# A change to a kernel

A Trainium2 kernel in raw Bass. Each change is traced through the code before it is run; then its result is given, and at the end why.

## The inputs

From the reference program:

~~~python
D_MODEL = 1024
BATCH = 1
SEQ = 512
DEPTH = 2
NORM_EPS = 1e-6
ROPE_BASE = 10000.0
RW_HEADS = 4
RW_HEAD_DIM = 64
RW_DIM = RW_HEADS * RW_HEAD_DIM
RW_DECAY_RANK = 32
RW_A_RANK = 32
RW_V_RANK = 32
RW_GATE_RANK = 64
RW_GN_EPS = 64e-5
RW_IN = 3 * RW_DIM + RW_DECAY_RANK + RW_A_RANK + RW_GATE_RANK
RET_HEADS = 4
RET_HEAD_DIM = 64
RET_DIM = RET_HEADS * RET_HEAD_DIM
RET_CHUNK = 128
RET_IN = 4 * RET_DIM
MLA_HEADS = 8
MLA_NOPE = 64
MLA_ROPE = 32
MLA_V = 64
MLA_Q_RANK = 384
MLA_KV_RANK = 256
MLA_DIM = MLA_HEADS * MLA_V
MLA_IN = MLA_Q_RANK + MLA_KV_RANK + MLA_ROPE
ATTN_BLOCK = 128
IN_DIM = RW_IN + RET_IN + MLA_IN
MIX_DIM = RW_DIM + RET_DIM + MLA_DIM
D_FF = -(-(8 * D_MODEL) // (3 * 256)) * 256
N_EVEN = (DEPTH + 1) // 2
N_ODD = DEPTH // 2
RG_WIDTH = D_MODEL
RG_HEADS = 8
RG_HEAD_DIM = RG_WIDTH // RG_HEADS
RG_CONV = 4
RG_C = 8.0
RG_CONV_LEFT = 2
SC_WIDTH = D_MODEL
SC_CONV = 3
SC_CONV_LEFT = 1
EVEN_IN = 2 * RG_WIDTH + 4 * SC_WIDTH
GLA_HEADS = 4
def setup_inputs(seed=0):
    out = dict(first_inputs(seed))
    for name, value in second_inputs(seed + 1).items():
        if name != "x":
            out[name + "_2"] = value
    return out
def setup_inputs(seed=0):
    import zlib
    import numpy as np
    out = dict(_drawn_inputs(seed))
    spreads = {}
    factors = {'rw_gn_b': 3.125,
     'rw_v0': 28.192,
     'mla_q_norm': 3.71,
     'rg_gate_b_2': 8.0,
     'rw_v1': 6.404,
     'rw_v2': 6.641}
    for name, (base, spread) in spreads.items():
        noise = np.random.default_rng([zlib.crc32(name.encode()), seed]).standard_normal(out[name].shape)
        drawn = base * np.exp(spread * noise) if base else spread * noise
        out[name] = jnp.asarray(drawn.astype(out[name].dtype))
    for name, factor in factors.items():
        out[name] = (out[name] * factor).astype(out[name].dtype)
    return out
~~~

## The kernel

This version passes the check below. Parts that the changes do not touch are left out, as marked.

~~~python
from collections import deque
from contextlib import ExitStack
import numpy as np
import concourse.bass as bass
from concourse import mybir
ALU = mybir.AluOpType
ACT = mybir.ActivationFunctionType
F32 = mybir.dt.float32
F32R = mybir.dt.float32r
I32 = mybir.dt.int32
AX_X = mybir.AxisListType.X
P = 128
D = 1024
T = 512
NT = T // P
DT = D // P
# ... lines 17 to 36 left out
GLA_CHUNK = 64
# ... lines 38 to 170 left out
def pack_slabs(x):
# ... lines 172 to 213 left out
    for m in range(DT):
        xa, za, xb, gb, gc, zb = (n * D + m * P for n in range(6))
# ... lines 216 to 282 left out
def two_blocks(nc, x_in, pos_in, slabs_in, par_in, small_in, gates_in, con_in, gain_in, out):
    with ExitStack() as ctx:
# ... lines 285 to 318 left out
        def A(t, n=1):
            return arena[:, t:t + n, :]
# ... lines 321 to 495 left out
        def taken(key):
            _, who, count = book[key]
            return released[who], count
        block = ctx.enter_context(nc.Block())
        @block.tensor
        def _(pe):
# ... lines 502 to 570 left out
            def norm_sum(tag):
                pe.wait_ge(ones_loaded, 16)
                pe.wait_ge(squares_summed, cnt.next(squares_summed))
                gemm(("ss", tag), "act", rows, [cst("ones")], [A(51)[:, 0, :]])
# ... lines 575 to 949 left out
            def norm_sum_both():
                pe.wait_ge(squares_summed, cnt.next(squares_summed))
                gemm(("ss", "even"), "act", rows, [cst("ones")], [A(10)[:, 0, :]])
                gemm(("ss", "final"), "act", rows, [cst("ones")], [A(51)[:, 0, :]])
# ... lines 954 to 973 left out
            for m in range(DT):
                w = split_tiles(split_slab(f"even_out{m}"), 0, 2 * DT)
                split_gemm(("eo", m), "act", [w[k] for k in EVEN_ORDER], [mix[k] for k in EVEN_ORDER],
# ... lines 977 to 982 left out
            gemm(("ss", "even_post"), "act", rows, [cst("ones")] * 2, [A(51)[:, 0, :], A(50)[:, 0, :]], output_squares)
# ... lines 984 to 1005 left out
            def odd_norm_sum():
                pe.wait_ge(odd_squares_summed, 1)
                gemm(("ss", "odd"), "act", rows, [cst("ones")], [A(8)[:, 0, :]])
# ... lines 1009 to 1058 left out
            def gla_scores(hd):
                long, short = (group(("gs", hd, n), "dve") for n in range(2))
                early, late = slice(0, GLA_CHUNK), slice(GLA_CHUNK, P)
                for j in range(NT):
                    js = slice(j * P, (j + 1) * P)
                    ss = slice(j * GLA_CHUNK, (j + 1) * GLA_CHUNK)
# ... lines 1065 to 1068 left out
                    pe.matmul(short[early, ss], keys[1][:, early], queries[1][:, early], start=(j == 0), stop=(j == NT - 1))
                    mm = pe.matmul(short[late, ss], keys[0][:, late], queries[0][:, late], start=(j == 0), stop=(j == NT - 1))
# ... lines 1071 to 1171 left out
        def _(act):
# ... lines 1173 to 1178 left out
            def inverse_root(key, to, n, eps=0):
                act.wait_ge(psum_ready, finished(key))
                b = bank(key)
                f(to, b[:, :], ACT.Ln, bias=epsilon[:, eps:eps + 1], scale=1.0 / n).then_inc(cnt.up(act_done), 1)
                act.wait_ge(cnt.sem, cnt.value)
                f(to, to, ACT.Exp, scale=-0.5).then_inc(cnt.up(act_released), 1)
# ... lines 1185 to 1216 left out
            for l in range(DEPTH):
# ... lines 1218 to 1242 left out
                inverse_root(("ss", ("attn", l)), rstd[:, :], D)
# ... lines 1244 to 1255 left out
                inverse_root(("mqs", l), A(51)[:, 0, :], Q_RANK)
                inverse_root(("mkvs", l), A(52)[:, 0, :], KV_RANK)
# ... lines 1258 to 1348 left out
                for hp in range(2):
                    inverse_root(("rss", l, hp), A(hp)[:, 0, :], 64)
# ... lines 1351 to 1399 left out
                for hp in range(2):
                    inverse_root(("yvar", l, hp), A(51 + hp)[:, 0, :], RW_HD, 1)
# ... lines 1402 to 1411 left out
                inverse_root(("ss", ("ffn", l)), rstd[:, :], D)
# ... lines 1413 to 1429 left out
                        for m in range(DT):
                            prepare(f"down{l}_{m}_0")
                for m in range(DT):
                    prepare(f"down{l}_{m}_1")
                    act.wait_ge(*taken(("down", l, m, 1)))
                    if l == DEPTH - 1:
                        if m >= 2:
                            act.wait_ge(gained_used, cnt.next(gained_used))
                        f(A(8 + m % 2)[:, 0, :], h[:, m, :], ACT.Square, scale=pr("final_norm", m)).then_inc(cnt.up(act_done), 1)
                        square_and_high(m, both_gains[:, m:m + 1], HN_HIGHS[m])
                    else:
                        square_and_high(m, pr(f"attn_norm{l + 1}", m), HN_HIGHS[m])
                act.wait_ge(square_used, cnt.next(square_used))
            prepare("even_xa_za0")
            act.preload_act_table_set(ROOTS)
            inverse_root(("ss", "even"), rstd[:, :], D, 3)
            inverse_root(("ss", "final"), A(28)[:, 0, :], D)
            def recurrence(m):
                for d in range(2):
                    for g in range(2):
                        act.wait_ge(psum_ready, finished(("gate_ri", m, d, g)))
                        b = bank(("gate_ri", m, d, g))
                        if m and d == 0 and g == 0:
                            act.wait_ge(gated_ready, cnt.next(gated_ready))
                        f(A(26 + 2 * d + g)[:, 0, :], b[:, :], ACT.Sigmoid,
                                     bias=pr("gate_b", (d * 2 + g) * DT + m)).then_inc(cnt.up(act_released), 1)
                act.wait_ge(cnt.sem, cnt.value)
                if m == 0:
                    prepare("even_xa_za1")
                for d in range(2):
                    r = A(26 + 2 * d)[:, 0, :]
                    f(A(48 + d)[:, 0, :], r, ACT.Tanh, scale=splus[:, d * DT + m:d * DT + m + 1]).then_inc(cnt.up(act_done), 1)
                    f(rg_a(d), r, ACT.Exp, scale=sp_t[:, 1, d * DT + m:d * DT + m + 1]).then_inc(cnt.up(act_done), 1)
                act.wait_ge(cnt.sem, cnt.value)
                for d in range(2):
                    f(A(26 + 2 * d)[:, 0, :], rg_a(d), ACT.Square).then_inc(cnt.up(conv_padded), 1)
                for d in range(2):
                    act.wait_ge(sqrt_ready, cnt.next(sqrt_ready))
                    f(A(48 + d)[:, 0, :], A(48 + d)[:, 0, :], ACT.Sqrt).then_inc(cnt.up(ebuf_used), 1)
            def gate_silu(m):
                if m >= 2:
                    act.wait_ge(mix_even_ready, cnt.next(mix_even_ready))
                scaled_silu(("za", m), A(21 + m % 2)[:, 0, :])
            def mix_high(k):
                high(EVEN_HIGH[k], A(k)[:, 0, :])
            gate_silu(0)
            for m in range(DT):
                prepare(f"even_xb_gc{m}")
                recurrence(m)
                if m < DT - 1:
                    prepare(f"even_xa_za{m + 1}")
                    prepare(f"even_gb_zb{m}")
                    gate_silu(m + 1)
                    if m:
                        act.wait_ge(silu_used, cnt.next(silu_used))
                    scaled_silu(("zb", m), A(25)[:, 0, :])
            prepare(f"even_gb_zb{DT - 1}")
            act.wait_ge(silu_used, cnt.next(silu_used))
            act.wait_ge(gated_ready, cnt.next(gated_ready))
            for k in EVEN_ORDER[0:7]:
                mix_high(k)
            act.wait_ge(psum_ready, finished(("zb", DT - 1)))
            act.wait_ge(mix_even_ready, cnt.next(mix_even_ready, 2))
            for k in EVEN_ORDER[7:11]:
                mix_high(k)
            scaled_silu(("zb", DT - 1), A(25)[:, 0, :])
            for k in EVEN_ORDER[11:15]:
                mix_high(k)
            prepare("even_out0")
            act.wait_ge(silu_used, cnt.next(silu_used))
            mix_high(EVEN_ORDER[15])
            act.preload_act_table_set(ROOTS)
            def outputs(name, tag, slab_of, base):
                for m in range(DT):
                    prepare(slab_of(m))
                    if m == DT - 1:
                        act.wait_ge(square_used, cnt.next(square_used))
                        act.wait_ge(psum_ready, finished((name, m)))
                        f(A(49 + m % 2)[:, 0, :], bank((name, m))[:, :], ACT.Square).then_inc(cnt.up(last_square_ready), 1)
                        at = slab_index["odd_qk1"]
# ... lines 1510 to 1516 stand in the diff
                    if m >= 2:
                        act.wait_ge(square_used, cnt.next(square_used))
                    act.wait_ge(cnt.sem, cnt.value)
                    f(A(49 + m % 2)[:, 0, :], A(base + m)[:, 0, :], ACT.Square).then_inc(cnt.up(square_ready), 1)
            outputs("eo", "even_post", lambda m: f"even_out{m}", 16)
            for m in range(DT):
                act.wait_ge(residual_ready, cnt.next(residual_ready))
                f(R(HN_HIGHS[m]), h[:, m, :], ACT.Copy, scale=pr("odd_pre", m)).then_inc(cnt.up(high_ready), 1)
                f(A(m)[:, 0, :], h[:, m, :], ACT.Square).then_inc(cnt.up(residual_square_ready), 1)
            slot = slab_index["odd_qk1"] % SLOTS
            f(ring_high[:, slot, SECOND_HALF], ring[:, slot, SECOND_HALF], ACT.Copy).then_inc(cnt.up(slab_high_ready), 1)
            splits.append("odd_qk1")
            prepare("odd_qk2")
            inverse_root(("ss", "odd"), rstd[:, :], D)
            prepare("odd_qk3")
            prepare("odd_lr")
            def gla_logs(hd):
                for d in range(2):
                    act.wait_ge(psum_ready, finished(("gz", hd, d)))
                    z = gla_t(hd, d, 1)
                    f(z, bank(("gz", hd, d))[:, :], ACT.Abs).then_inc(cnt.up(act_done), 1)
                    act.wait_ge(cnt.sem, cnt.value)
                    f(z, z, ACT.Exp, scale=-1.0).then_inc(cnt.up(act_done), 1)
                    act.wait_ge(cnt.sem, cnt.value)
                    f(z, z, ACT.Ln, bias=1.0).then_inc(cnt.up(gla_log_ready), 1)
            def gla_exps(hd):
                for half in range(2):
                    act.wait_ge(psum_ready, finished(("gc", hd, half)))
                    for d in range(2):
                        cum = bank(("gc", hd, half))[:, d * 256:(d + 1) * 256].rearrange("p (j t) -> p j t", t=GLA_CHUNK)
                        end = GLA_CHUNK - 1 if d == 0 else 0
                        f(halves(gla_t(hd, d, 1))[:, :, half, :], cum, ACT.Exp, scale=1 / 16.0).then_inc(cnt.up(act_done), 1)
                        f(halves(gla_t(hd, d, 2))[:, :, half, :], cum, ACT.Exp, scale=-1 / 16.0).then_inc(cnt.up(act_done), 1)
                        filled = cnt.value
                        f(gla_dec[:, hd % 3, d, :].rearrange("p (j s) -> p j s", s=2)[:, :, half], cum[:, :, end],
                          ACT.Exp, scale=1 / 16.0).then_inc(cnt.up(act_released if d else act_done), 1)
                act.wait_ge(act_done, filled)
                for d in range(2):
                    middle = GLA_CHUNK - 1 if d == 0 else GLA_CHUNK
                    f(gla_pair(hd, d)[:, :, middle::P], cst("ones")[:, 0:2 * NT].rearrange("p (a j) -> p a j", a=2),
                      ACT.Copy).then_inc(cnt.up(gla_exps_ready), 1)
            for n in range(4):
                prepare(f"odd_v{n}")
                if 1 <= n <= 2:
                    gla_exps(n - 1)
                if n < 2:
                    gla_logs(n)
                if n == 0:
                    act.wait_ge(rstd_column_ready, cnt.next(rstd_column_ready))
                for jj in range(2):
                    act.wait_ge(psum_ready, finished(("gv", n, jj)))
                    b = bank(("gv", n, jj))
                    dst = A(8 + 4 * jj, 4).rearrange("p (i a) d -> p i (a d)", i=2)
                    for i in range(2):
                        ins = f(dst[:, i, n * 256:(n + 1) * 256], b[:, i * 256:(i + 1) * 256], ACT.Copy,
                                scale=rstd_token[:, 2 * jj + i:2 * jj + i + 1])
                        ins.then_inc(cnt.up(act_released if i else act_done), 1)
            for m in range(8):
                if m < 6:
                    prepare(f"odd_r{m // 2}")
                scaled_silu(("gr", m), A(16 + m)[:, 0, :])
            act.preload_act_table_set(ROOTS)
            def gla_kt(hd):
                for d in range(2):
                    copy_out(("gkt", hd, d), A(GLA_KT + d)[:, 0, :])
            def gla_out(hd):
                if hd >= 2:
                    act.wait_ge(gla_o_used, cnt.next(gla_o_used))
                for eh in range(2):
                    act.wait_ge(psum_ready, finished(("go", hd, eh)))
                    b = bank(("go", hd, eh))
                    f(gla_out_tile(hd, eh), b[:, :], ACT.Copy).then_inc(cnt.up(act_done), 1)
                    f(gla_square_tile(hd, eh), b[:, :], ACT.Square).then_inc(cnt.up(act_released), 1)
            def gla_inverse_root(hd):
                inverse_root(("gss", hd), gla_root_tile(hd), GLA_DV)
            def gla_highs(hd):
                act.wait_ge(gla_mix_ready, cnt.next(gla_mix_ready))
                for m in (2 * hd, 2 * hd + 1):
                    high(16 + m, A(gla_mix(m))[:, 0, :])
            def tokens(j):
                for n in range(2):
                    copy_out(("ht", j, n), token_h(j, n))
            gla_kt(0)
            gla_logs(2)
            tokens(0)
            gla_kt(1)
            gla_exps(2)
# ... lines 1604 to 1624 left out
            for n in range(2):
                for j in range(NT):
# ... lines 1627 to 1630 left out
                    if n == 0:
                        f(out_rstd[:, 0, j:j + 1], out_squares[:, j, 0:1], ACT.Identity, bias=epsilon[:, 0:1],
                          scale=1.0 / D).then_inc(cnt.up(act_done), 1)
                        if j == NT - 1:
                            prepare("odd_out1_0")
                    else:
                        f(out_rstd[:, 1, j:j + 1], out_squares[:, j, 1:2], ACT.Ln, bias=out_rstd[:, 0, j:j + 1],
                          scale=1.0 / D).then_inc(cnt.up(act_done), 1)
# ... lines 1639 to 1641 left out
        def _(dve):
# ... lines 1643 to 1758 left out
            for l in range(DEPTH):
# ... lines 1760 to 1803 left out
                dve.wait_ge(*taken(("ss", ("attn", l))))
# ... lines 1805 to 2054 left out
                dve.wait_ge(*taken(("ss", ("ffn", l))))
# ... lines 2056 to 2089 left out
            dve.wait_ge(*taken(("ss", "even")))
            rstd_squared = A(52)[:, 0, :]
            tt(rstd_squared, rstd[:, :], rstd[:, :], MUL).then_inc(cnt.up(dve_done), 1)
            dve.wait_ge(*taken(("ss", "final")))
# ... lines 2094 to 2116 left out
                    dve.wait_ge(cnt.sem, cnt.value)
                    step = slice(None) if d == 0 else slice(None, None, -1)
                    dve.tensor_tensor_scan(A(50 + d)[:, 0, step], rg_a(d)[:, step], i[:, step], 0.0,
                                                  MUL, ADD).then_inc(cnt.up(gated_ready if d else dve_done), 1)
                dve.wait_ge(gated_ready, m + 1)
                dve.wait_ge(cnt.sem, cnt.value)
                tt(A(50)[:, 0, :], A(50)[:, 0, :], A(51)[:, 0, :], ADD).then_inc(cnt.up(dve_done), 1)
                dve.wait_ge(cnt.sem, cnt.value)
                tt(A(m)[:, 0, :], A(50)[:, 0, :], A(21 + m % 2)[:, 0, :], MUL).then_inc(cnt.up(mix_even_ready), 1)
            def convolved(m):
                ua = A(19 + m % 2)[:, 0, :]
                scaled(("xa", m), xa[:, 2:2 + T])
                scale_bank(("za", m))
                dve.wait_ge(dve_released, taken(("xa", m))[1])
                ts(ua, xa[:, 0:T], pr("conv_w", m), pr("conv_b", m), MUL, ADD).then_inc(cnt.up(dve_done), 1)
                for k in range(1, 4):
                    dve.wait_ge(cnt.sem, cnt.value)
                    stt(ua, xa[:, k:k + T], pr("conv_w", k * DT + m), ua, MUL, ADD).then_inc(cnt.up(conv_ready if k == 3 else dve_done), 1)
            def short_conv_input(m):
                dve.wait_ge(psum_ready, finished(("xb", m)))
                tt(A(23)[:, 0, :], bank(("xb", m))[:, :], rstd_squared, MUL).then_inc(cnt.up(dve_released), 1)
            def short_conv(m):
                c = A(24)[:, 0, :]
                dve.wait_ge(psum_ready, finished(("gc", m)))
                b = bank(("gc", m))
                dve.wait_ge(*taken(("xb", m)))
                tt(xg[:, 1:1 + T], b[:, :], A(23)[:, 0, :], MUL).then_inc(cnt.up(dve_released), 1)
                dve.wait_ge(cnt.sem, cnt.value)
                ts(c, xg[:, 0:T], pr("sc_w", m), None, MUL).then_inc(cnt.up(dve_done), 1)
                for k in range(1, 3):
                    dve.wait_ge(cnt.sem, cnt.value)
                    stt(c, xg[:, k:k + T], pr("sc_w", k * DT + m), c, MUL, ADD).then_inc(cnt.up(dve_done), 1)
                dve.wait_ge(cnt.sem, cnt.value)
            def mix_low(k):
                low(k, A(k)[:, 0, :], EVEN_HIGH[k])
            convolved(0)
            for m in range(DT):
                c, yb = A(24)[:, 0, :], A(DT + m)[:, 0, :]
                prepare(f"even_xb_gc{m}")
                short_conv_input(m)
                if m:
                    gated_inputs(m)
                    short_conv(m)
                else:
                    short_conv(m)
                    gated_inputs(m)
                    prepare("even_xa_za1")
                gated(m)
                if m < DT - 1:
                    prepare(f"even_xa_za{m + 1}")
                    convolved(m + 1)
                prepare(f"even_gb_zb{m}")
                dve.wait_ge(psum_ready, finished(("gb", m)))
                b = bank(("gb", m))
                tt(yb, b[:, :], c, MUL).then_inc(cnt.up(dve_released), 1)
                last = m == DT - 1
                if last:
                    for k in EVEN_ORDER[0:7]:
                        mix_low(k)
                scale_bank(("zb", m))
                dve.wait_ge(*taken(("gb", m)))
                tt(yb, yb, rstd[:, :], MUL).then_inc(cnt.up(dve_done), 1)
                if last:
                    for k in EVEN_ORDER[7:11]:
                        mix_low(k)
                dve.wait_ge(cnt.sem, cnt.value)
                dve.wait_ge(*taken(("zb", m)))
                tt(yb, yb, A(25)[:, 0, :], MUL).then_inc(cnt.up(silu_used), 1)
            for k in EVEN_ORDER[11:15]:
                mix_low(k)
            prepare("even_out0")
            mix_low(EVEN_ORDER[15])
            def post_norm(tag, gain, signal, slab_of, base, pre=None):
                sum_squares(lambda m: prepare(slab_of(m)))
                slot = slab_index["odd_qk1"] % SLOTS
                dve.wait_ge(odd_half_high, 1)
                tt(ring_low[:, slot, FIRST_HALF], ring[:, slot, FIRST_HALF], ring_high[:, slot, FIRST_HALF].bitcast(F32),
                   SUB).then_inc(cnt.up(odd_half_split), 1)
                dve.wait_ge(*taken(("ss", tag)))
                gained = []
# ... lines 2197 to 2203 stand in the diff
                        dve.wait_ge(dve_done, gained[m - 1])
                        tt(h[:, m - 1, :], h[:, m - 1, :], A(base + m - 1)[:, 0, :], ADD).then_inc(cnt.up(signal), 1)
                    if pre and m >= 2:
                        gained_low(m - 2, pr(pre, m - 2), HN_LOWS[m - 2], HN_HIGHS[m - 2])
                dve.wait_ge(slab_high_ready, cnt.next(slab_high_ready))
                tt(ring_low[:, slot, SECOND_HALF], ring[:, slot, SECOND_HALF], ring_high[:, slot, SECOND_HALF].bitcast(F32),
                   SUB).then_inc(cnt.up(slab_split), 1)
                splits.append("odd_qk1")
            post_norm("even_post", "even_post", residual_ready, lambda m: f"even_out{m}", 16, "odd_pre")
            prepare("odd_qk2")
            dve.wait_ge(*taken(("ss", "odd")))
            cp(stat[:, 0, 0:1], stat[:, 1, 0:1]).then_inc(cnt.up(rstd_token_ready), 1)
            for m in range(8):
                dve.wait_ge(psum_ready, finished(("qk", m)))
                stt(A(m)[:, 0, :], bank(("qk", m))[:, :], P ** -0.5 if m < 4 else 1.0, rstd[:, :], MUL,
                    MUL).then_inc(cnt.up(dve_released), 1)
                prepare(f"odd_qk{m // 2}")
            prepare("odd_lr")
            dve.memset(A(24)[GATE_BIAS:GATE_BIAS + 1, 0, :], 1.0).then_inc(cnt.up(gate_ones_ready), 1)
            scaled("lr", A(24)[0:32, 0, :], slice(0, 32))
            norm_columns("odd")
            def gla_log_gates(hd):
                for d in range(2):
                    dve.wait_ge(gla_log_ready, cnt.next(gla_log_ready))
                    stt(gla_t(hd, d, 0), bank(("gz", hd, d))[:, :], 0.0, gla_t(hd, d, 1), MIN, SUB).then_inc(cnt.up(dve_released), 1)
            def gla_decayed(hd):
                for d in range(2):
                    dve.wait_ge(gla_exps_ready, cnt.next(gla_exps_ready))
                    kst, q, k = (gla_t(hd, d, i) for i in range(3))
                    dve.wait_ge(*taken(("qk", 7)))
                    if d == 0:
                        dec = gla_dec[:, hd % 3, :, :].rearrange("p d (j s) -> p d j s", s=2)
                        tt(gla_through[:, hd % 3, :, :], dec[:, :, :, 0], dec[:, :, :, 1], MUL).then_inc(cnt.up(dve_done), 1)
                    tt(k, k, A(4 + hd)[:, 0, :], MUL).then_inc(cnt.up(dve_done), 1)
                    tt(q, q, A(hd)[:, 0, :], MUL).then_inc(cnt.up(dve_done), 1)
                    dve.wait_ge(dve_done, cnt.value - 1)
                    to_end = gla_dec[:, hd % 3, d, 1 - d::2, None].broadcast_to((P, NT, P))
                    ch = lambda ap: ap.rearrange("p (j t) -> p j t", t=P)
                    tt(ch(kst), ch(k), to_end, MUL).then_inc(cnt.up(gla_inputs_ready if d else dve_done), 1)
            def gla_reads(hd):
                for d in range(2):
                    from_start = gla_dec[:, hd % 3, d, d::2, None].broadcast_to((P, NT, P))
                    ch = lambda ap: ap.rearrange("p (j t) -> p j t", t=P)
                    tt(ch(gla_read(hd, d)), ch(gla_t(hd, d, 1)), from_start, MUL).then_inc(cnt.up(gla_reads_ready if d else dve_done), 1)
            def gla_masked(hd):
                f4 = lambda ap: ap.rearrange("p (j t) -> p j t", t=P)
                pt = A(GLA_PT + hd % 2)[:, 0, :]
                within = (A(47)[:, 0, :] if hd == 3 else ring_tile(ring_high_plain, 6))[:, 0:256].rearrange(
                    "p (j t) -> p j t", t=GLA_CHUNK)
                if hd == 0:
                    dve.wait_ge(psum_ready, finished(("gr", 7)))
                for n in range(2):
                    dve.wait_ge(psum_ready, finished(("gs", hd, n)))
                tt(f4(pt), f4(bank(("gs", hd, 0))[:, :]), cst("gla_long")[:, None, :].broadcast_to((P, NT, P)),
                   MUL).then_inc(cnt.up(dve_released), 1)
                tt(within, bank(("gs", hd, 1))[:, 0:256].rearrange("p (j t) -> p j t", t=GLA_CHUNK),
                   cst("gla_short")[:, None, :].broadcast_to((P, NT, GLA_CHUNK)), MUL).then_inc(cnt.up(dve_released), 1)
                dve.wait_ge(cnt.sem, cnt.value)
                for half in range(2):
                    r = slice(GLA_CHUNK * half, GLA_CHUNK * (half + 1))
                    own = halves(pt)[r, :, half, :]
                    tt(own, own, within[r], ADD).then_inc(cnt.up(gla_pt_ready if half else dve_done), 1)
            def gla_states(hd):
                dve.wait_ge(psum_ready, finished(("gkv", hd, 0)))
                both = (flat(35, 3) if hd % 2 else ring_low_plain[:, OUT_SLOT, :])[:, 0:512]
                cp(both, bank(("gkv", hd, 0))[:, :]).then_inc(cnt.up(dve_released), 1)
                for step in range(1, NT - 1):
                    dve.wait_ge(psum_ready, finished(("gkv", hd, step)))
                    dve.wait_ge(cnt.sem, cnt.value)
                    b = bank(("gkv", hd, step))
                    for d in range(2):
                        j = step if d == 0 else NT - 1 - step
                        stt(gla_state(hd, d, step + 1), gla_state(hd, d, step), gla_through[:, hd % 3, d, j:j + 1],
                            b[:, d * 256:(d + 1) * 256], MUL, ADD).then_inc(cnt.up(dve_released if d else dve_done), 1)
            def gla_gated(hd):
                dve.wait_ge(*taken(("gss", hd)))
                for eh in range(2):
                    o = gla_out_tile(hd, eh)
                    stt(o, o, pr("gla_norm", eh), gla_root_tile(hd), MUL, MUL).then_inc(cnt.up(dve_done), 1)
                dve.wait_ge(cnt.sem, cnt.value)
# ... lines 2284 to 2452 left out
def kernel(**inputs):
# ... lines 2454 to 2456 left out
    arrays = {
# ... lines 2458 to 2464 left out
        "gain_in": np.ascontiguousarray(np.broadcast_to(x["odd_norm_post_2"][0], (P, D))),
# ... lines 2466 to 2468 left out
    out = nc.dram_tensor("out", (P, NT, D), F32, kind="ExternalOutput").ap()
# ... lines 2470 to 2472 left out
    return y.transpose(1, 0, 2).reshape(1, T, D)
~~~

## The check

Each version is built for the chip and then run in the instruction-level simulator with its race detector on. The run must end, and the outputs must be finite and agree with the reference within bounds. A version can fail by a data race, a semaphore race, a deadlock, NaN or inf, wrong values, a read of memory that it has not written, or a refusal by the build. The simulator fills memory that was never written with NaN and refuses most reads of bytes that still belong to an earlier tile.

## Change 1, to the kernel above

~~~diff
--- before.py
+++ after.py
@@ -1510,7 +1510,6 @@
                         act.wait_ge(slab_loaded[at % SLOTS], 16 * (at // SLOTS + 1))
                         f(ring_high[:, at % SLOTS, FIRST_HALF], ring[:, at % SLOTS, FIRST_HALF],
                           ACT.Copy).then_inc(cnt.up(odd_half_high), 1)
-                        inverse_root(("ss", tag), A(52)[:, 0, :], D)
                     copy_out((name, m), A(base + m)[:, 0, :])
                     if m == DT - 1:
                         break
@@ -2197,7 +2196,6 @@
                 for m in range(DT + 2):
                     if m < DT:
                         y = A(base + m)[:, 0, :]
-                        dve.wait_ge(*taken(("eo", m)))
                         stt(y, y, pr(gain, m), A(52)[:, 0, :], MUL, MUL).then_inc(cnt.up(dve_done), 1)
                         gained.append(cnt.value)
                     if 1 <= m <= DT:
~~~

### Trace

1. The hunks.
- Hunk 1, ACT, `outputs`, trip m == DT-1 = 7: removes `inverse_root(("ss", tag), A(52)[:, 0, :], D)`. It touches the PSUM bank of `("ss", "even_post")`, arena tile 52, one `act_done` increment, one `act_released` increment and a `psum_ready` wait.
- Hunk 2, DVE, `post_norm`: removes `dve.wait_ge(*taken(("eo", m)))` before each `stt` on `A(base + m)`, with base 16. It touches only the wait on the release semaphore.

2. What the removed call carried. `inverse_root` waits `psum_ready` for `finished(key)`, runs `Ln` from the bank into `to` with `act_done` +1, waits for that, then runs `Exp` in place with `.then_inc(cnt.up(act_released), 1)`. So tile 52 loses its writer and `act_released` loses one increment. The call was the only printed release of the `("ss", "even_post")` bank.

3. Who counts that release? PE still issues `gemm(("ss", "even_post"), "act", ...)`, whose owner is "act". `taken(key)` returns `released[who], count` from `book`. The code that fills `book` is left out. The unchanged PE calls still register the group, and the printed ACT code no longer releases it.

4. Numbers around the point. Call the `act_released` value after `("eo", 6)` is copied R. PE creates `("eo", 7)` in the m loop and `("ss", "even_post")` after it. In creation order their counts are R+1 and R+2. Before the change ACT releases the ss bank first (R+1) and then `copy_out((name, 7))` gives R+2, so the DVE wait on the ss count covers both. After the change only `copy_out` remains, and the value stops at R+1. The body of `copy_out` is left out; its group is "act" owned, so one release per bank is what the books require.

5. The DVE side. `post_norm` still runs `dve.wait_ge(*taken(("ss", tag)))`, a wait for R+2. Only after it come the `stt` loop and the `ADD` into `h` that increments `signal`, which is `residual_ready`.

6. Can ACT supply R+2 by a later instruction? After the `break`, `outputs` returns and ACT enters `for m in range(DT): act.wait_ge(residual_ready, cnt.next(residual_ready))`. For m = 0 that needs the first DVE `ADD`. The following activations raise `high_ready` and `residual_square_ready`, not `act_released`. The next printed `act_released` increment is `inverse_root(("ss", "odd"), ...)`, behind all eight `residual_ready` waits. ACT waits for DVE and DVE waits for ACT. The Trainium skill gives these queues as strict FIFO, so neither can step past its wait.

7. Could the books give ss the lower count, R+1, in the unseen lines? Then `copy_out` of `("eo", 7)` would satisfy the ss wait and DVE would go on. The missing increment persists, however. Later `dve.wait_ge(*taken(("ss", "odd")))` expects a value one above what ACT reaches with `inverse_root(("ss", "odd"), ...)`. ACT's next releases lie in `gla_exps` and the `gv` copies. Before them, `gla_logs(0)` waits on `("gz", 0, d)`. That gate input comes from `scaled("lr", ...)` on DVE, which stands after its ss odd wait. This closes in a cycle too.

8. Tile 52 on that alternative path. DVE wrote it as `rstd_squared`, by `tt(rstd_squared, rstd[:, :], rstd[:, :], MUL)`, so the `stt` would scale by an old even-layer value: finite and wrong, not unwritten. In the main ordering the `stt` is never reached. Even in the alternative the run stops before its output is compared.

9. Hunk 2. Is `A(16 + m)` read before ACT's copy lands? The trips m = 0 to 7 stand behind the ss wait. With the R+2 count that wait lies beyond all eight `eo` counts, so the removed waits ask for nothing more. With R+1 the last copy is itself the increment that meets it. The removal adds no early read in either case.

10. Weighing. The deleted call drops an `act_released` increment that unchanged waits still count. On every schedule DVE stalls at the `("ss", "even_post")` wait while ACT stalls at the first `residual_ready`. Stale tile 52 ranks below, since it is not consumed first. A builder check on unbalanced books is not visible. The forecast is a deadlock.

Verdict before the run: it deadlocks (chance of passing: 2 in 100).

### Result

The version deadlocked.

~~~text
DeadlockException: Deadlock detected!
simulate(): machine quiescent with 72 timeline(s) still parked — deadlock:
  core 0 I-10296: parked on SemWait { wait: SyncWait { sync_type: semaphore, id: 117, ant_name: Some("parts_ready"), wait_mode: sem_ge_imm, wait_value: Some(127), wait_reg: None }, receive_overhead_ns: 29 }
  core 0 I-
~~~

## Trying a fix

Steps 4 to 6 found it. The cut message shows only I-10296 parked on `parts_ready` at 127, likely a downstream wait. Restoring hunk 1's line supplies both tile 52's root and the `act_released` increment; an increment alone would leave old data there. Hunk 2 stays.

~~~diff
--- before.py
+++ after.py
@@ -1511,4 +1511,5 @@
                         f(ring_high[:, at % SLOTS, FIRST_HALF], ring[:, at % SLOTS, FIRST_HALF],
                           ACT.Copy).then_inc(cnt.up(odd_half_high), 1)
+                        inverse_root(("ss", tag), A(52)[:, 0, :], D)
                     copy_out((name, m), A(base + m)[:, 0, :])
                     if m == DT - 1:
~~~

ACT again releases the ss bank at R+1 and `("eo", 7)` at R+2, so DVE can pass its ss wait, with tile 52 holding the new root. The remaining risk is hunk 2: if the unseen book gave ss the count R+1, the ss wait would not cover the copy into `A(23)`. PE issues `("eo", 7)` before ss, which makes R+2 much likelier and the removed waits redundant. Chance of passing: 93 in 100.

The patched version passed the check.

The last run confirms that the restored call cures the deadlock and that the check passes without the eight `eo` waits. It gives up hunk 1 whole and keeps hunk 2, so the patched version is the first kernel with hunk 2 alone; hunk 1 was never run without hunk 2. The run fits the count R+2 for ss; the try took that from PE's order, since the lines that fill `book` are left out. The patched version was not run on a chip.

## Why change 1 failed

A wait for at least a count on a shared semaphore is met only when the increments made on it add up to at least the count that the wait names; here that is the group's count on `act_released`. The rule is read from `taken`, which returns `released[who], count`, and from the printed releases; the lines that fill `book` are left out. Before the change the `Exp` of `inverse_root` made up the count, and the ss wait, with R+2, covered the `eo` copies too. A chip would stall likewise, because the Trainium skill makes the ScalarE and VectorE queues strict FIFO (not run).

The trace in hindsight. The forecast was right, and for the real cause. Steps 4 to 6 decided it, and they hold. Steps 3 and 4 rested on the left-out `book` and `copy_out`; step 7 was a hedge on unseen numbering, and its link from "lr" to the gz group also ran through left-out lines. The patched version passes with the `eo` waits still absent, which bears out step 9 for the R+2 count. With the call back before `copy_out`, a count of R+1 for ss would have let DVE pass the ss wait before the last copy; the clean run fits R+2 but does not by itself prove it. The stale tile 52 of step 8 is absent there, since the call writes it again. The message does not show the DVE or ACT wait itself.

To carry over. When a removed call both writes a tile and releases a PSUM bank, look for waits elsewhere that still count its increment, then check whether a later increment on that engine can arrive before the engine itself needs the blocked one.
